# A change to a kernel

A Trainium2 kernel in raw Bass. Each change is traced through the code before it is run; then its result is given, and at the end why.

## The inputs

From the reference program:

~~~python
D_MODEL = 1024
BATCH = 1
SEQ = 128
DEPTH = 2
DEC_BATCH = 1
DEC_SEQ = 512
PAST_LEN = 128
GRID_W = 64
HEAD_DIM = 64
N_HEADS = 8
N_KV_HEADS = 2
ATTN_WIDTH = N_HEADS * HEAD_DIM
KV_WIDTH = N_KV_HEADS * HEAD_DIM
POOL_WIDTH = D_MODEL - ATTN_WIDTH
POOL_WINDOWS = (2, 4, 8, 16)
N_POOL_GROUPS = 4
POOL_GROUP_DIM = POOL_WIDTH // N_POOL_GROUPS
IN_WIDTH = ATTN_WIDTH + 2 * KV_WIDTH + POOL_WIDTH
D_FF = 2816
CONV_WIDTH = 3
Q_BLOCK = 128
ROPE_THETA = 10000.0
EPS = 1e-6
N_MOD = 6
kernel_name = 'hybrid_attn_pool_diffusion_trunk'
_drawn_inputs = setup_inputs
def setup_inputs(seed: int = 0) -> dict:
    key = jax.random.key(seed)
    ks = jax.random.split(key, 24)
    nrm = jax.random.normal
    f32 = jnp.float32
    d = D_MODEL
    return {
        'x_prompt': nrm(ks[0], (BATCH, SEQ, d), f32),
        'x_sample': nrm(ks[1], (DEC_BATCH, DEC_SEQ, d), f32),
        'cache_k': nrm(ks[2], (DEC_BATCH, DEPTH, PAST_LEN, N_KV_HEADS, HEAD_DIM), f32),
        'cache_v': nrm(ks[3], (DEC_BATCH, DEPTH, PAST_LEN, N_KV_HEADS, HEAD_DIM), f32),
        'c': nrm(ks[4], (DEC_BATCH, d), f32),
        'c_ctx': nrm(ks[5], (d,), f32),
        'w_mod': nrm(ks[6], (DEPTH, d, N_MOD * d), f32) * (0.5 * d ** -0.5),
        'b_mod': nrm(ks[7], (DEPTH, N_MOD * d), f32) * 0.01,
        'norm1_g': 1.0 + 0.05 * nrm(ks[8], (DEPTH, d), f32),
        'w_in': nrm(ks[9], (DEPTH, d, IN_WIDTH), f32) * d ** -0.5,
        'q_norm_g': 1.0 + 0.05 * nrm(ks[10], (DEPTH, HEAD_DIM), f32),
        'k_norm_g': 1.0 + 0.05 * nrm(ks[11], (DEPTH, HEAD_DIM), f32),
        'w_pool': nrm(ks[12], (DEPTH, N_POOL_GROUPS, POOL_GROUP_DIM, POOL_GROUP_DIM), f32) * POOL_GROUP_DIM ** -0.5,
        'pool_scale': 1.0 + 0.05 * nrm(ks[13], (DEPTH, POOL_WIDTH), f32),
        'w_out': nrm(ks[14], (DEPTH, d, d), f32) * d ** -0.5,
        'norm2_g': 1.0 + 0.05 * nrm(ks[15], (DEPTH, d), f32),
        'w_up': nrm(ks[16], (DEPTH, d, 2 * D_FF), f32) * d ** -0.5,
        'conv_w': nrm(ks[17], (DEPTH, CONV_WIDTH, 2 * D_FF), f32) * CONV_WIDTH ** -0.5,
        'conv_b': nrm(ks[18], (DEPTH, 2 * D_FF), f32) * 0.01,
        'w_down': nrm(ks[19], (DEPTH, D_FF, d), f32) * D_FF ** -0.5,
        'final_norm_g': 1.0 + 0.05 * nrm(ks[20], (d,), f32),
    }
def setup_inputs(seed=0):
    import zlib
    import numpy as np
    out = dict(_drawn_inputs(seed))
    spreads = {}
    factors = {'cache_k': 8.0,
     'cache_v': 6.665,
     'b_mod': 3.696,
     'q_norm_g': 8.0,
     'pool_scale': 3.926,
     'conv_b': 8.0}
    for name, (base, spread) in spreads.items():
        noise = np.random.default_rng([zlib.crc32(name.encode()), seed]).standard_normal(out[name].shape)
        drawn = base * np.exp(spread * noise) if base else spread * noise
        out[name] = __import__('jax').numpy.asarray(drawn.astype(out[name].dtype))
    for name, factor in factors.items():
        out[name] = (out[name] * factor).astype(out[name].dtype)
    return out
~~~

## The kernel

This version passes the check below. Parts that the changes do not touch are left out, as marked.

~~~python
from contextlib import ExitStack
import numpy as np
import concourse.bass as bass
from concourse import mybir
F32 = mybir.dt.float32
F32R = mybir.dt.float32r
ALU = mybir.AluOpType
ACT = mybir.ActivationFunctionType
AX_X = mybir.AxisListType.X
P = 128
HALF = P // 2
QUAD = 32
# ... lines 13 to 41 left out
def build(nc, x_prompt, x_sample, cache_k, cache_v, c, c_ctx, w_mod, b_mod, norm1_g, w_in,
# ... lines 43 to 46 left out
    T = TP + TS
# ... lines 48 to 51 left out
    AW = D - NPOOL * P
    NH = AW // HD
# ... lines 54 to 57 left out
    NQ = AW // P
# ... lines 59 to 74 left out
    IN_COLUMN = [AW + 2 * KV + P * g for g in range(NPOOL)] + [AW, AW + KV] + [P * t for t in range(NQ)]
    NE = 1 + NQ
    E_TILE = [IN_K] + [IN_Q + t for t in range(NQ)]
# ... lines 78 to 88 left out
        at = 0 if b == 1 else NH // 2
# ... lines 90 to 97 left out
    with ExitStack() as ctx:
        def sb(name, shape, dt=F32, at=ctx):
            return at.enter_context(nc.sbuf_tensor(name, shape, dt))
        def sem(name):
            return ctx.enter_context(nc.semaphore(name))
# ... lines 103 to 130 left out
        rq = sb("rq", [P, 2, NQ * NT * 2])
# ... lines 132 to 139 left out
        with ExitStack() as inputs:
# ... lines 141 to 151 left out
            with ExitStack() as own:
                qk = sb("qk", [P, 3, T], at=own)
                k_rstd = sb("k_rstd", [P, T], at=own)
                keys = sb("keys", [P, T + PAST], at=own)
                q_st = sb("q_st", [P, NH, T], F32R, at=own)
# ... lines 157 to 183 left out
        V_FIN = (2, 44)
        N_ROWS = (114, 88, 52)
        assert 2 * NF == 44 and NK == 8
        def v(L, place, i, n=1):
            return vec[:, L, place[0], ds(place[1] + i, n)]
        s_const, s_rows, s_x = sem("const_loaded"), sem("rows_loaded"), [sem(f"x_loaded{b}") for b in range(5)]
        s_crow = sem("cond_rows_loaded")
        s_vec_t, s_vec = sem("vec_transposed"), sem("vec_ready")
        s_cond, s_eps = sem("cond_ready"), sem("eps_ready")
        s_xt, s_xe, s_xe_dve = sem("x_transposed"), sem("x_evacuated"), sem("x_evacuated_by_vector")
        s_c32, s_c32z = sem("cond_columns_ready"), sem("cond_columns_cleared")
        s_frow, s_fcol, s_fmod = sem("first_rows_copied"), sem("first_columns_done"), sem("first_feature_ready")
        s_fgain, s_fsum = sem("first_gain_ready"), sem("first_columns_summed")
        s_xhat = sem("x_scaled")
        s_raw = [sem(f"w_loaded{i}") for i in range(2)]
        s_whi, s_wlo = sem("w_hi_ready"), sem("w_lo_ready")
        s_lin, s_free = sem("lin_done"), sem("lin_free")
        s_gain, s_mfirst = sem("gain_ready"), sem("first_used")
        s_xsq = sem("x_squares_summed")
        s_mraw = [sem(f"mod_loaded{i}") for i in range(2)]
        s_macc, s_mred, s_mod = sem("mod_accumulated"), sem("mod_reduced"), sem("mod_ready")
        s_mpart = sem("mod_part_summed")
        s_sld, s_second = [sem(f"second_loaded{i}") for i in range(2)], sem("second_used")
        s_srow, s_st = sem("second_rows_copied"), sem("second_transposed")
        s_xupd, s_sq, s_ss, s_ss0 = sem("x_updated"), sem("squares_ready"), sem("squares_summed"), sem("sum_cleared")
        s_stat, s_sd, s_rstd, s_bc = sem("stat_done"), sem("std_ready"), sem("rstd_ready"), sem("rstd_spread")
        s_nt, s_hhi, s_h = sem("normed"), sem("h_hi_ready"), sem("h_ready")
        s_lina, s_xa, s_sqa, s_ssa = sem("lin_a_done"), sem("x_a_updated"), sem("squares_a_ready"), sem("squares_a_summed")
        s_ya, s_yta, s_y7, s_yt7 = sem("y_a_gained"), sem("y_a_transposed"), sem("y_b_gained"), sem("y_b_transposed")
        s_ye7 = sem("y_b_copied")
        s_stata, s_sda, s_rstda, s_bca = sem("stat_a_done"), sem("std_a_ready"), sem("rstd_a_ready"), sem("rstd_a_spread")
        s_nta, s_hhia, s_ha = sem("normed_a"), sem("h_a_hi_ready"), sem("h_a_ready")
        s_qsq, s_qst, s_qsd, s_qrs = sem("qk_squared"), sem("qk_stat"), sem("qk_std"), sem("qk_rstd_ready")
        s_nrq, s_kn, s_shuf = sem("rq_negated"), sem("key_normed"), sem("qk_shuffled")
        s_rp, s_qk = sem("rope_part"), sem("qk_ready")
        s_vf, s_vt, s_val, s_pkt, s_pk = sem("v_copied"), sem("v_transposed"), sem("values_ready"), sem("past_transposed"), sem("past_key_ready")
        s_kt, s_kout = sem("new_key_transposed"), sem("new_key_copied")
        s_past, s_wp = sem("past_loaded"), sem("w_pool_loaded")
        s_out = sem("outputs_written")
# ... lines 223 to 228 stand in the diff
        s_ctr, s_tap, s_silu = sem("conv_centre"), sem("conv_tap"), sem("silu_ready")
        s_act, s_ahi, s_alo = sem("act_ready"), sem("act_hi_ready"), sem("act_lo_ready")
        s_y, s_yt, s_ye, s_yn = sem("y_gained"), sem("y_transposed"), sem("y_copied"), sem("y_normed")
        s_yns = sem("y_normed_by_scalar")
        block = ctx.enter_context(nc.Block())
        w_in_v = [w_in[L].rearrange("(k p) n -> p k n", p=P) for L in range(DEPTH)]
        w_out_v = [w_out[L].rearrange("(k p) n -> p k n", p=P) for L in range(DEPTH)]
        w_up_v = [w_up[L].rearrange("(k p) n -> p k n", p=P) for L in range(DEPTH)]
        w_down_v = [w_down[L].rearrange("(k p) n -> p k n", p=P) for L in range(DEPTH)]
        def unit(C, k):
            return (C - 4) * NK + k
        def mlp_chunks(L, g):
            first = L * N_MOD + 5 + 3 * g
            return [C if C < DEPTH * N_MOD else None for C in range(first, first + 3)]
        def o_place(G):
            _, b, pairs = GROUPS[G]
            at = ((G // 2 + (1 if b == 0 else 0)) % 2) * 512
            src = pair[3][:, at:at + len(pairs) * P].rearrange("p (t c) -> p t c", t=len(pairs))
            return src, (slice(None), slice(pairs[0], pairs[-1] + 1), slice(b * P, (b + 1) * P))
        pooled_place = [lin[2], lin[0], lin[1], lin[2]]
        def turned_place(i):
            return pair[2][:, 0:T] if i < NU - 2 else lin[i % 2]
        def rq_of(sign, i):
            b, h = UNITS[i]
            at = (h // 2 * NT + b) * 2 + h % 2
            return rq[:, sign, at:at + 1]
        def y_place(m):
            return pair[2 + m % 2][:, 0:T]
        def n_copied(b):
            return NK - 2 if b in A_TILES else NK - 1
        def y_rest(b):
            if b in Y_SCALAR:
                return pair[3][:, 512:768] if b in A_TILES else pair[3][:, 768:768 + P]
            at = 768 + Y_VECTOR[1:].index(b) * P if b in B_TILES else 512
            return pair[2][:, at:at + n_rest(b) * P]
        def n_rest(b):
            return NK - n_copied(b)
        def up_result(g, j, s):
            return lin[2 + s if g == 0 and isinstance(j, int) and j == 1 else s]
# ... lines 268 to 403 left out
        def _(pool):
# ... lines 405 to 430 left out
            for L in range(DEPTH):
                if L > 0:
                    pool.wait_ge(s_lin, tile_in(L))
                else:
                    pool.wait_ge(s_mfirst, NK // 2)
                    pool.wait_ge(s_sd, 1)
                    pool.wait_ge(s_xt, NK)
                    pool.wait_ge(s_vec, DEPTH)
                for at in (0, U_P + TP, U_S + TS):
                    pool.memset(u[:, :, at:at + PAD], 0.0).then_inc(s_upad, 1)
                done = L * sum(range(1, NPOOL + 1))
                pool.wait_ge(s_upad, 3 * (L + 1))
                if L == 0:
                    pool.wait_ge(s_const, 16)
                for g in range(NPOOL):
                    pool.wait_ge(s_u, 2 * (L * NPOOL + g + 1))
                    src, lo, hi = u[:, g, :], 0, U_W
                    for r in range(g + 1):
                        left, right = (1, 0) if r == 0 else (2 ** (r - 1), 2 ** (r - 1))
                        lo, hi = lo + left, hi - right
                        dst = tree[:, r % 2, :]
                        if r == 0 and L * NPOOL + g > 0:
                            pool.wait_ge(s_pooled, L * NPOOL + g)
                        if r > 0:
                            pool.wait_ge(s_tstep, done)
                        pool.tensor_tensor(dst[:, lo:hi], src[:, lo - left:hi - left], src[:, lo + right:hi + right],
                                           ALU.add).then_inc(s_tstep, 1)
                        done += 1
                        src = dst
                    pool.wait_ge(s_tstep, done)
                    for s, (at, n) in enumerate(((U_P, TP), (U_S, TS))):
                        for e_, a0 in enumerate((at, at + n - PAD)):
                            pool.tensor_tensor(src[:, a0:a0 + PAD], src[:, a0:a0 + PAD], edge[:, g, s, e_, :],
                                               ALU.mult).then_inc(s_tree, 1)
                for e in range(NE):
                    E = L * NE + e
                    tgt = keys[:, TP + PAST:TP + PAST + TS] if e == 0 else qk[:, e % 3, TP:T]
                    if E > 0:
                        pool.wait_ge(s_qk, E)
                    pool.wait_ge(s_shuf, E + 1)
                    pool.tensor_tensor(rope[:, 1, :], rope[:, 0, :], sin, ALU.mult).then_inc(s_rp, 1)
# ... lines 472 to 477 stand in the diff
                add_halves(2 * L + 1)
                for g in range(NG):
                    def gate(j, L=L, g=g):
                        n = (L * NG + g) * FG + j
                        pool.wait_ge(s_silu, n + 1)
                        pool.wait_ge(s_tap, 8 * n + 8)
                        pool.tensor_tensor(silu_a[:, :], silu_a[:, :], conv[:, 1, :], ALU.mult).then_inc(s_act, 1)
                        pool.wait_ge(s_act, n + 1)
                        pool.tensor_copy(act_hi[:, j, :], silu_a[:, :]).then_inc(s_ahi, 1)
                        pool.wait_ge(s_ahi, n + 1)
                        pool.tensor_tensor(act_lo[:, j, :], silu_a[:, :], act_hi[:, j, :].bitcast(F32),
                                           ALU.subtract).then_inc(s_alo, 1)
                    with pool.Fori(0, FG) as j:
                        gate(j)
                clear_sum(2 * L + 2)
                for m in range(NK - 2):
                    add_squares(2 * L + 2, m)
                add_halves(2 * L + 2)
        @block.scalar
        def _(act_e):
            def hi(n, s, nk):
                act_e.wait_ge(s_raw[s], 16 * slot_loads(n, s))
                if not isinstance(n, int) or n >= 2:
                    act_e.wait_ge(s_lin, n - 1)
                act_e.activation(w_hi[:, s, 0:nk, :], w_raw[:, s, 0:nk, :], ACT.Copy).then_inc(s_whi, 1)
            def slot_loads(n, s):
                return n // 2 + 1 if isinstance(n, int) else (n - s) // 2 + 1
            def hi_own(n):
                s = n % 2
                act_e.wait_ge(s_raw[s], 16 * slot_loads(n, s))
                act_e.activation(own_place(n)[0], w_raw[:, s, 0:NK, :], ACT.Copy).then_inc(s_whi, 1)
            def hi_at(base, i, s, nk):
                act_e.wait_ge(s_raw[s], 16 * (i + (base // 2 + 1)))
                act_e.wait_ge(s_lin, 2 * i + (base + s - 1))
                act_e.activation(w_hi[:, s, 0:nk, :], w_raw[:, s, 0:nk, :], ACT.Copy).then_inc(s_whi, 1)
            def squares(i, upd, m):
                act_e.wait_ge(s_xupd, upd)
                if m >= 2:
                    act_e.wait_ge(s_ss, adds(i - 1) + m - 1)
# ... lines 517 to 590 left out
                                 ACT.Square, accum_out=rtok[:, b:b + 1]).then_inc(s_xsq, 1)
            act_e.wait_ge(s_eps, 2)
            act_e.wait_ge(s_xsq, NT)
            act_e.activation(rtok[:, :], rtok[:, :], ACT.Sqrt, bias=eps[:, 0:1], scale=1.0 / D).then_inc(s_sd, 1)
            for k in XE_SCALAR:
                act_e.wait_ge(s_xt, k + 1)
                act_e.activation(x[:, k, :], pair[k % 2][:, 0:T], ACT.Copy).then_inc(s_xe, 1)
            hi(0, 0, NK)
            for k in range(NK):
                if k == 0 or k % 2 == 1 and k + 1 < NK:
                    f = (k + 1) // 2
                    act_e.wait_ge(s_mfirst, f + 1)
                    if f >= 2:
                        act_e.wait_ge(s_fcol, f - 1)
                    act_e.activation(first_rows[:, f % 2, :], pair[2][:, f % 2 * 512:(f % 2 + 1) * 512], ACT.Copy).then_inc(s_frow, 1)
                if k == 0:
                    for L in range(DEPTH):
                        act_e.wait_ge(s_vec_t, L + 2)
                        for t in range(3):
                            ins = act_e.activation(vec[:, L, t, 0:N_ROWS[t]], pair[L][:, t * P:t * P + N_ROWS[t]], ACT.Copy)
                        ins.then_inc(s_vec, 1)
                    hi(1, 1, NK)
                act_e.wait_ge(*((s_fmod, k + 1) if k < NK - 1 else (s_gain, 1)))
                act_e.wait_ge(s_xhat, k + 1)
                if k >= 2:
                    act_e.wait_ge(s_h, 2 * (k - 1))
                for ci, a, b in SEG:
                    act_e.activation(sq[:, k % 2, a:b], xhat[:, k, a:b], ACT.Identity,
                                     scale=gain[:, 0, 0, ci, k:k + 1],
                                     bias=mod[:, 0, 0, ci, k:k + 1]).then_inc(s_nt, 1)
                act_e.wait_ge(s_nt, 2 * (k + 1))
                act_e.activation(in_hi[:, k, :], sq[:, k % 2, :], ACT.Copy).then_inc(s_hhi, 2)
            for L in range(DEPTH):
                if L == 0:
                    hi_own(tile_in(L) + 2)
                def k_std():
                    act_e.wait_ge(s_qst, L * NE + 1)
                    act_e.activation(k_rstd[:, :], lin[2], ACT.Sqrt, bias=eps[:, 0:1], scale=1.0 / HD).then_inc(s_qsd, 1)
                def q_std():
# ... lines 630 to 638 stand in the diff
                for n in range(N_IN):
                    N = tile_in(L) + n
                    if L == 0 and n == NK + 1:
                        act_e.wait_ge(s_second, NK)
                        act_e.activation(second_rows, pair[3][:, 512:1024], ACT.Copy).then_inc(s_srow, 1)
                    act_e.wait_ge(s_lin, N + 1)
                    e = e_of(n)
                    if e is not None:
                        E = L * NE + e
                        if e >= 2:
                            act_e.wait_ge(s_qst, E - 1)
                        elif L > 0:
                            act_e.wait_ge(s_stat, 2 * L)
                        act_e.activation(sq[:, E % 2, :], lin[n % 2], ACT.Square).then_inc(s_qsq, 1)
# ... lines 653 to 659 stand in the diff
                            act_e.activation(qk[:, e % 3, :], lin[n % 2], ACT.Copy, scale=v(L, V_QG, 0)).then_inc(s_free, 1)
                    elif n == IN_V:
                        act_e.activation(v_feat[:, :], lin[n % 2], ACT.Copy).then_inc(s_free, 1)
                    if N + 2 not in OWN:
                        hi(N + 2, n % 2, NK)
                    if n == IN_K + 1:
                        k_std()
                    if n == IN_Q + 1:
                        act_e.wait_ge(s_vt, L + 1)
                        if L > 0:
                            act_e.wait_ge(s_out, 16 * 2 * L)
                            act_e.wait_ge(s_o, L * NU)
                        act_e.activation(val[:, :, :], pair[2][:, 0:T].rearrange("p (t c) -> p t c", t=NT),
                                         ACT.Copy).then_inc(s_val, 1)
                        act_e.activation(keys[:, TP:TP + PAST], pair[2][:, T:T + P], ACT.Copy).then_inc(s_pk, 1)
                        act_e.wait_ge(s_val, L + 1)
                        act_e.dma_start(new_v[0, L].rearrange("t h d -> t (h d)"), val[:, 0, :]).then_inc(s_out, 16)
                        act_e.wait_ge(s_qk, L * NE + 1)
                        act_e.wait_ge(s_pk, L + 1)
                        for g in range(KV // HD):
                            for a in (g * HALF, (1 - g) * HALF):
                                act_e.activation(k_hi[a:a + HALF, g, :], keys[g * HALF:(g + 1) * HALF, :],
                                                 ACT.Copy).then_inc(s_ks_hi, 1)
                    if n == IN_Q + 2:
                        act_e.wait_ge(s_kt, L + 1)
                        act_e.activation(k_out[:, :], pair[2][:, T:T + P], ACT.Copy).then_inc(s_kout, 1)
                        act_e.wait_ge(s_kout, L + 1)
                        act_e.dma_start(new_k[0, L].rearrange("t h d -> t (h d)"), k_out[:, :]).then_inc(s_out, 16)
                    if IN_Q < n < N_IN - 1:
                        q_hi(n - IN_Q)
                for g in range(NPOOL):
                    act_e.wait_ge(s_pm, L * NPOOL + g + 1)
                    act_e.activation(in_hi[:, NQ + g, :], pooled_place[g], ACT.Copy,
                                     scale=v(L, V_PS, g)).then_inc(s_phi, 1)
                    if g == 1:
                        q_std()
                    if g == 2:
                        act_e.preload_act_table(ACT.Exp)
                for i in range(NU + 4):
                    if i < NU:
                        un = L * NU + i
                        nkeys = P if UNITS[i][0] == 0 else T
                        act_e.wait_ge(s_neg, un + 1)
                        if i >= 3:
                            act_e.wait_ge(s_pt, un - 2)
# ... lines 705 to 714 stand in the diff
                        act_e.wait_ge(s_pt, L * NU + j + 1)
                        if j >= 4:
                            act_e.wait_ge(s_o, L * NU + j - 3)
                        act_e.activation(prob_place[j % 4][:, 0:nkeys], turned_place(j)[:, 0:nkeys], ACT.Copy).then_inc(s_pte, 1)
                    if i - 4 in GROUP_END:
                        src, dst = o_place(GROUP_END[i - 4])
                        act_e.wait_ge(s_o, L * NU + i - 3)
                        act_e.activation(in_hi[dst], src, ACT.Copy).then_inc(s_ohi, 1)
                up = tile_up(L, 0)
                out = tile_out(L)
                act_e.preload_act_table(ACT.Sqrt)
                for m in range(N_OUT - 2):
                    N = out + m
                    act_e.wait_ge(s_lin, N + 1)
                    hi(N + 2, m % 2, NK)
                    squares(2 * L + 1, upd_out(L) + m + 1, m)
                norm(2 * L + 1, L, 1, out + N_OUT - 2, upd_out(L), True, (0, 4))
                act_e.preload_act_table(ACT.Silu)
                for g in range(NG):
                    def up_iter(j, nxt, nk, L=L, g=g):
                        n = (L * NG + g) * FG + j
                        base = tile_up(L, g)
                        for s in range(2):
                            act_e.wait_ge(s_lin, 2 * j + (base + s + 1))
                            if L + g > 0 or not isinstance(j, int) or j > 0:
                                if s == 0:
                                    act_e.wait_ge(s_silu, n)
                                else:
                                    act_e.wait_ge(s_act, n)
                            act_e.activation(conv[:, s, :], up_result(g, j, s), ACT.Identity, bias=v(L, V_CONVB, s * NF + g * FG + j),
                                             scale=v(L, V_TAP[1], s * NF + g * FG + j)).then_inc(s_ctr, 1)
                            if isinstance(nxt, int):
                                if g > 0 or j > 0:
                                    hi(nxt + s, s, nk)
                            else:
                                hi_at(base + 2, j, s, nk)
                        act_e.wait_ge(s_tap, 8 * n + 4)
                        if L + g > 0 or not isinstance(j, int) or j > 0:
                            act_e.wait_ge(s_alo, n)
# ... lines 754 to 805 left out
        def _(dve):
# ... lines 807 to 810 left out
            def o_low(L, G):
                src, dst = o_place(G)
                dve.wait_ge(s_ohi, L * NO + G + 1)
                dve.tensor_tensor(in_lo[dst], src, in_hi[dst].bitcast(F32), ALU.subtract).then_inc(s_olo, 1)
            def lo(n, s, nk):
                dve.wait_ge(s_whi, n + 1)
                if isinstance(n, int) and n in OWN:
                    hi_, lo_ = own_place(n)
                    dve.tensor_tensor(lo_, w_raw[:, s, 0:nk, :], hi_.bitcast(F32), ALU.subtract).then_inc(s_wlo, 1)
                    return
                dve.tensor_tensor(w_lo[:, s, 0:nk, :], w_raw[:, s, 0:nk, :], w_hi[:, s, 0:nk, :].bitcast(F32),
                                  ALU.subtract).then_inc(s_wlo, 1)
# ... lines 823 to 879 left out
            def norm(i, L, which, n, res, C, early, after):
# ... lines 881 to 890 left out
                def low(k, half):
                    for ci, a, b in SEG_A if half == 0 else SEG_B:
# ... lines 893 to 896 left out
                        dve.scalar_tensor_tensor(out=in_lo[:, k, a:b], in0=norm_t[:, k % 2, a:b],
                                                 scalar=mod[:, L, 3 * which, ci, k:k + 1],
                                                 in1=in_hi[:, k, a:b].bitcast(F32),
                                                 op0=ALU.add, op1=ALU.subtract).then_inc(s_ha if half == 0 else s_h, 1)
# ... lines 901 to 983 left out
                       .then_inc(*((s_fmod, 1) if m < NK - 1 else (s_gain, 1)))
            dve.wait_ge(s_bc, 1)
            for k in range(2):
                scaled_x(k)
            lo(0, 0, NK)
            dve.wait_ge(s_vec, 1)
            dve.scalar_tensor_tensor(out=first_gain[:, :], in0=v(0, V_BMOD, NK, NK), scalar=1.0, in1=v(0, V_N1, 0, NK),
                                     op0=ALU.add, op1=ALU.mult).then_inc(s_fgain, 1)
            dve.wait_ge(s_fgain, 1)
            first_mod(0)
            lo(1, 1, NK)
            for k in range(NK):
                if k + 2 < NK:
                    scaled_x(k + 2)
                if k % 2 == 1 and k + 1 < NK:
                    first_mod((k + 1) // 2)
                dve.wait_ge(s_hhi, 2 * (k + 1))
                dve.tensor_tensor(in_lo[:, k, :], sq[:, k % 2, :], in_hi[:, k, :].bitcast(F32), ALU.subtract).then_inc(s_h, 2)
            for L in range(DEPTH):
                def k_norm():
                    dve.wait_ge(s_qsd, 2 * L + 1)
                    dve.reciprocal(k_rstd[:, :], k_rstd[:, :]).then_inc(s_qrs, 1)
                    dve.wait_ge(s_qrs, 2 * L + 1)
                    dve.wait_ge(s_free, L * (N_IN - NPOOL) + 1)
                    for d, a, b in ((keys[:, 0:TP], 0, TP), (keys[:, TP + PAST:], TP, T)):
                        ins = dve.scalar_tensor_tensor(out=d, in0=qk[:, 0, a:b], scalar=v(L, V_KG, 0),
                                                       in1=k_rstd[:, a:b], op0=ALU.mult, op1=ALU.mult)
                    ins.then_inc(s_kn, 1)
                    dve.wait_ge(s_kn, L + 1)
                def q_recip():
                    dve.wait_ge(s_qsd, 2 * L + 2)
                    dve.reciprocal(rq[:, 0, :], rq[:, 0, :]).then_inc(s_qrs, 1)
                    dve.wait_ge(s_qrs, 2 * L + 2)
                    dve.tensor_scalar(rq[:, 1, :], rq[:, 0, :], -1.0, None, ALU.mult).then_inc(s_nrq, 1)
                def shuffle(e):
                    E = L * NE + e
                    if e > 0:
                        dve.wait_ge(s_free, L * (N_IN - NPOOL) + E_TILE[e] - IN_K + 1)
                    if E > 0:
# ... lines 1023 to 1032 stand in the diff
                def window_end(g):
                    dve.wait_ge(s_tree, 4 * (L * NPOOL + g + 1))
                    for at, n in ((U_P, TP), (U_S, TS)):
                        ins = dve.scalar_tensor_tensor(out=u[:, g, at:at + n], in0=tree[:, g % 2, at:at + n],
                                                       scalar=1.0 / WINDOWS[g], in1=u[:, g, at:at + n],
                                                       op0=ALU.mult, op1=ALU.subtract)
                    ins.then_inc(s_pooled, 1)
                def pool_low(g):
                    dve.wait_ge(s_phi, L * NPOOL + g + 1)
                    dve.scalar_tensor_tensor(out=in_lo[:, NQ + g, :], in0=pooled_place[g], scalar=v(L, V_PS, g),
                                             in1=in_hi[:, NQ + g, :].bitcast(F32), op0=ALU.mult,
                                             op1=ALU.subtract).then_inc(s_plo, 1)
                for n in range(N_IN):
                    N = tile_in(L) + n
                    dve.wait_ge(s_lin, N + 1)
                    if n < NPOOL:
                        if n == 0:
                            dve.wait_ge(s_upad, 3 * (L + 1))
                        src = lin[2 if n == 2 else n % 2]
                        dve.tensor_copy(u[:, n, U_P:U_P + TP], src[:, 0:TP]).then_inc(s_u, 1)
                        dve.tensor_copy(u[:, n, U_S:U_S + TS], src[:, TP:T]).then_inc(s_u, 1)
                    if n >= IN_Q:
                        shuffle(e_of(n))
                    if L == 0 or n > 0:
                        lo(N + 2, n % 2, NK)
                    if e_of(n - 1) == 0:
                        k_norm()
                        shuffle(0)
                    if 2 <= n < 2 + NPOOL:
                        window_end(n - 2)
                    if n == IN_Q + 1:
                        for g in range(KV // HD):
                            for i, a in enumerate((g * HALF, (1 - g) * HALF)):
                                dve.wait_ge(s_ks_hi, (L * 2 + g) * 2 + 1)
                                own = slice(g * HALF, (g + 1) * HALF)
                                dve.tensor_tensor(k_lo[a:a + HALF, g, :], keys[own, :], k_hi[own, g, :].bitcast(F32),
                                                  ALU.subtract).then_inc(s_ks, 1)
                    if IN_Q < n < N_IN - 1:
                        q_low(n - IN_Q)
                    if L == 0 and n == N_IN - 1:
                        mod_finish(2)
                        mod_finish(3)
                for g in range(NPOOL):
                    pool_low(g)
                    if g == 1:
                        q_recip()
                for i in range(NU + 1):
                    if i < NU:
                        un = L * NU + i
                        nkeys = P if UNITS[i][0] == 0 else T
                        dve.wait_ge(s_s, un + 1)
                        dve.tensor_reduce(small[:, i % 3, 3:4], lin[i % 2][:, 0:nkeys], AX_X, ALU.max).then_inc(s_max, 1)
                        dve.wait_ge(s_max, un + 1)
                        if i >= 3:
                            dve.wait_ge(s_exp, un - 2)
                        if i == 0:
                            dve.wait_ge(s_nrq, L + 1)
                        dve.tensor_tensor(small[:, i % 3, 0:1], small[:, i % 3, 3:4], rq_of(1, i), ALU.mult)\
                           .then_inc(s_neg, 1)
                    if i > 0:
                        un, j = L * NU + i - 1, (i - 1) % 3
                        nkeys = P if UNITS[i - 1][0] == 0 else T
                        dve.wait_ge(s_exp, un + 1)
                        dve.reciprocal(small[:, j, 2:3], small[:, j, 1:2]).then_inc(s_rec, 1)
# ... lines 1097 to 1106 stand in the diff
                for m in range(N_OUT - 2):
                    N = tile_out(L) + m
                    if m == 0:
                        dve.wait_ge(s_mod, L * N_MOD + 3)
                    residual(N, m % 2, L, 2, m)
                    lo(N + 2, m % 2, NK)
                    if L == 0 and m < 4:
                        for s in range(2):
                            mod_unit(4, 2 * m + s, s)
                    if L == 0 and m == 4:
                        mod_part_sums(4)
                norm(2 * L + 1, L, 1, tile_out(L) + N_OUT - 2, (L, 2), 4 if L == 0 else None, True, (0, 4))
                for g in range(NG):
                    base = tile_up(L, g)
                    A, B, C = mlp_chunks(L, g)
                    def up_iter(j, nxt, nk, chunk=None, j0=0, L=L, g=g, base=base):
                        n = (L * NG + g) * FG + j
                        for s in range(2):
                            dve.wait_ge(s_ctr, 2 * n + s + 1)
                            tap = 4 * (2 * n + s)
                            for r, (t, sh) in enumerate(((0, -1), (2, 1))):
                                for ci, a, b in SEG:
                                    d0, d1 = (a + 1, b) if sh < 0 else (a, b - 1)
                                    if r == 1:
                                        dve.wait_ge(s_tap, tap + ci + 1)
                                    ins = dve.scalar_tensor_tensor(
                                        out=conv[:, s, d0:d1], in0=up_result(g, j, s)[:, d0 + sh:d1 + sh],
                                        scalar=v(L, V_TAP[t], s * NF + g * FG + j), in1=conv[:, s, d0:d1],
                                        op0=ALU.mult, op1=ALU.add).then_inc(s_tap, 1)
                            if isinstance(nxt, int):
                                if g > 0 or j > 0:
                                    lo(nxt + s, s, nk)
                            else:
                                lo(2 * j + (base + 2 + s), s, nk)
                            mod_unit_at(chunk, 2 * j + (s - 2 * j0), s, j - j0, isinstance(j, int) and j == j0 and s == 0)
                    up_iter(0, base + 2, NK, A)
                    up_iter(1, base + 4, NK, A)
                    with dve.Fori(2, 4) as j:
                        up_iter(j, None, NK, A)
# ... lines 1146 to 1197 left out
        def _(pe):
# ... lines 1199 to 1441 left out
            def q_stat(E):
                pe.wait_ge(s_qsq, E + 1)
                if E % NE == 0:
                    ins = product(lin[2], head_ones, sq[:, E % 2, :], True, True)
                else:
                    if E % NE == 1:
                        pe.wait_ge(s_qsd, 2 * (E // NE) + 1)
                    for b in range(NT):
                        c = ((E % NE - 1) * NT + b) * 2
                        ins = pe.matmul(pair[3][:, c:c + 2], sq[:, E % 2, b * P:(b + 1) * P], head_ones[:, 0:P:HD],
                                        start=True, stop=True)
                ins.then_inc(s_qst, 1)
            for L in range(DEPTH):
# ... lines 1455 to 1485 left out
                        pe.wait_ge(s_srow, 1)
                        for t in range(4):
                            ins = pe.transpose(pair[3][:, 512 + t * P:512 + (t + 1) * P], second_rows[:, t * P:(t + 1) * P], ident)
                        ins.then_inc(s_st, 1)
                    if n == IN_Q:
                        pe.wait_ge(s_qsd, 2 * L + 1)
                        pe.wait_ge(s_free, L * (N_IN - NPOOL) + IN_V - IN_K + 1)
                        pe.wait_ge(s_past, 32 * (L + 1))
                        for b in range(NT):
                            pe.transpose(pair[2][:, b * P:(b + 1) * P], v_feat[:, b * P:(b + 1) * P], ident)
                        pe.transpose(pair[2][:, T:T + P], past[:, 0, :], ident).then_inc(s_vt, 1)
                    if n == IN_Q + 2:
                        pe.wait_ge(s_pk, L + 1)
                        pe.wait_ge(s_kn, L + 1)
                        pe.transpose(pair[2][:, T:T + P], keys[:, 0:P], ident).then_inc(s_kt, 1)
                pe.wait_ge(s_wp, 16 * (L + 1))
                pe.wait_ge(s_val, L + 1)
                spare = pair[3][:, 512:512 + P]
                for g in range(NPOOL):
                    pe.wait_ge(s_pooled, L * NPOOL + g + 1)
                    if g == 0:
                        pe.wait_ge(s_kout, L + 1)
                    elif g < 3:
                        pe.wait_ge(s_free, L * (N_IN - NPOOL) + N_IN - 2 + g - IN_K)
                    else:
                        pe.wait_ge(s_plo, L * NPOOL + 1)
                    d = pooled_place[g]
                    pe.matmul(d[:, 0:TP], wp[:, g, :], u[:, g, U_P:U_P + TP], start=True, stop=True)
                    cut = EDGE - TP
                    pe.matmul(d[:, TP:EDGE], wp[:, g, :], u[:, g, U_S:U_S + cut], start=True, stop=True)
                    pe.matmul(d[:, EDGE:T], wp[:, g, :], u[:, g, U_S + cut:U_S + TS], start=True,
                              stop=True).then_inc(s_pm, 1)
                    if g == 1:
                        q_stat(L * NE + NQ)
                def scores(i):
                    b, h = UNITS[i]
                    un = L * NU + i
                    if i < 2:
                        pe.wait_ge(s_plo, L * NPOOL + 2 + i)
# ... lines 1525 to 1531 stand in the diff
                            ins = pe.matmul(lin[i % 2][:, oc:oc + n], q_st[:, h, b * P:(b + 1) * P],
                                            kk[:, h // GRP, kc:kc + n], start=r == 0, stop=r == 1)
                    ins.then_inc(s_s, 1)
                def transpose_prob(i):
                    un = L * NU + i
                    pe.wait_ge(s_prob, un + 1)
                    if i == 0:
                        pe.wait_ge(s_val, L + 1)
                        pe.wait_ge(s_plo, (L + 1) * NPOOL)
                    elif i < NU - 2:
                        pe.wait_ge(s_pte, un)
                    for kt in range(1 if UNITS[i][0] == 0 else NT):
                        ins = pe.transpose(turned_place(i)[:, kt * P:(kt + 1) * P], prob[i % 3][:, kt * P:(kt + 1) * P], ident)
                    ins.then_inc(s_pt, 1)
                def weigh_pair(i, part):
                    b, h = UNITS[i]
                    pos = i // (NH + 2)
                    un = L * NU + i
                    g = h // GRP
                    pe.wait_ge(s_pte, un + 2)
                    if b == 0:
                        if pos > 0:
                            pe.wait_ge(s_olo, L * NO + 2 * pos)
                        c = (pos + 1) % 2 * 512
                    else:
                        if h == 0 and pos > 0:
                            pe.wait_ge(s_olo, L * NO + 2 * pos - 1)
                        if h == 0 and pos == 0:
                            pe.wait_ge(s_qsd, 2 * (L + 1))
                        c = (pos % 2) * 512 + h // 2 * P
                    nkt = 1 if b == 0 else NT
                    for kt in range(min(nkt, 3)) if part == 0 else range(3, nkt):
                        vv = val[:, 0, g * HD:(g + 1) * HD] if b == 0 else \
                            past[:, 1, g * HD:(g + 1) * HD] if kt == 0 else val[:, kt, g * HD:(g + 1) * HD]
                        for side in range(2):
                            ins = pe.matmul(pair[3][side * HALF:(side + 1) * HALF, c:c + P], vv,
                                            prob_place[(i + side) % 4][:, kt * P:(kt + 1) * P],
                                            start=kt == 0, stop=kt == nkt - 1)
                            if kt == nkt - 1:
                                ins.then_inc(s_o, 1)
# ... lines 1572 to 1590 left out
                out_order = list(range(NQ, NK)) + list(range(NQ))
# ... lines 1592 to 1660 left out
~~~

## The check

Each version is built for the chip and then run in the instruction-level simulator with its race detector on. The run must end, and the outputs must be finite and agree with the reference within bounds. A version can fail by a data race, a semaphore race, a deadlock, NaN or inf, wrong values, a read of memory that it has not written, or a refusal by the build. The simulator fills memory that was never written with NaN and refuses most reads of bytes that still belong to an earlier tile.

## Change 1, to the kernel above

~~~diff
--- before.py
+++ after.py
@@ -223,6 +223,8 @@
         s_upad, s_u, s_tree, s_tstep, s_pooled = sem("pads_cleared"), sem("u_ready"), sem("window_sums"), sem("tree_step"), sem("pooled")
         s_pm, s_phi, s_plo = sem("pool_mixed"), sem("pool_hi"), sem("pool_lo")
         s_qs_hi, s_qs, s_ks_hi, s_ks = sem("query_hi"), sem("query_split"), sem("key_hi"), sem("keys_split")
+        s_qp_hi, s_qp = sem("late_query_hi"), sem("late_query_split")
+        NS = NQ - 2
         s_first, s_const0 = [sem(f"first_loaded{i}") for i in range(8)], sem("ident_loaded")
         s_s, s_max, s_neg, s_exp, s_rec, s_prob = sem("scores_done"), sem("max_ready"), sem("neg_max_ready"), sem("exp_done"), sem("reciprocal_ready"), sem("prob_ready")
         s_pt, s_pte, s_o, s_ohi, s_olo = sem("prob_transposed"), sem("prob_t_ready"), sem("head_done"), sem("o_hi"), sem("o_lo")
@@ -472,6 +474,17 @@
                     pool.tensor_tensor(tgt, tgt, cos, ALU.mult).then_inc(s_rp, 1)
                     pool.wait_ge(s_rp, 2 * E + 2)
                     pool.tensor_tensor(tgt, tgt, rope[:, 1, :], ALU.add).then_inc(s_qk, 1)
+                    if e > NS:
+                        pool.wait_ge(s_qk, E + 1)
+                        for i in range(2):
+                            a, o = i * HALF, (1 - i) * HALF
+                            H = 2 * (L * (NQ - NS) + e - 1 - NS) + i
+                            pool.tensor_copy(q_st[a:a + HALF, 2 * (e - 1) + i, :], qk[a:a + HALF, e % 3, :]).then_inc(s_qp_hi, 1)
+                            pool.wait_ge(s_qp_hi, H + 1)
+                            pool.tensor_tensor(q_st[o:o + HALF, 2 * (e - 1) + i, :], qk[a:a + HALF, e % 3, :],
+                                               q_st[a:a + HALF, 2 * (e - 1) + i, :].bitcast(F32),
+                                               ALU.subtract).then_inc(s_qp, 1)
+                            pool.wait_ge(s_qp, H + 1)
                 clear_sum(2 * L + 1)
                 for m in range(NK - 2):
                     add_squares(2 * L + 1, m)
@@ -630,9 +643,9 @@
                     act_e.wait_ge(s_qst, (L + 1) * NE)
                     act_e.activation(rq[:, 0, :], pair[3][:, 0:NQ * NT * 2], ACT.Sqrt, bias=eps[:, 1:2],
                                      scale=1.0 / (HD * SCALE ** 2)).then_inc(s_qsd, 1)
-                def q_hi(e, heads=(0, 1)):
+                def q_hi(e):
                     act_e.wait_ge(s_qk, L * NE + e + 1)
-                    for i in heads:
+                    for i in range(2):
                         a = i * HALF
                         act_e.activation(q_st[a:a + HALF, 2 * (e - 1) + i, :], qk[a:a + HALF, e % 3, :],
                                          ACT.Copy).then_inc(s_qs_hi, 1)
@@ -653,7 +666,7 @@
                         if e == 3:
                             act_e.wait_ge(s_kn, L + 1)
                         elif e > 3:
-                            act_e.wait_ge(s_qs, 2 * (L * NQ + e - 3))
+                            act_e.wait_ge(s_qs, 2 * (L * NS + e - 3))
                         if e == 0:
                             act_e.activation(qk[:, 0, :], lin[n % 2], ACT.Copy).then_inc(s_free, 1)
                         else:
@@ -705,10 +718,6 @@
                         act_e.activation(prob[i % 3][:, 0:nkeys], lin[i % 2][:, 0:nkeys], ACT.Exp,
                                          bias=small[:, i % 3, 0:1], scale=rq_of(0, i),
                                          accum_out=small[:, i % 3, 1:2]).then_inc(s_exp, 1)
-                        if i in (0, 1):
-                            q_hi(3, (i,))
-                        if i in (3, 4):
-                            q_hi(NQ, (i - 3,))
                     if 2 <= i < NU + 2:
                         j = i - 2
                         nkeys = P if UNITS[j][0] == 0 else T
@@ -1023,10 +1032,10 @@
                         dve.wait_ge(s_rp, 2 * E)
                     latent = keys[:, TP + PAST:] if e == 0 else qk[:, e % 3, TP:T]
                     dve.stream_shuffle(rope[:, 0, :], latent, [(i + 16) % 32 for i in range(32)]).then_inc(s_shuf, 1)
-                def q_low(e, heads=(0, 1)):
-                    for i in heads:
+                def q_low(e):
+                    for i in range(2):
                         a, o = i * HALF, (1 - i) * HALF
-                        dve.wait_ge(s_qs_hi, 2 * (L * NQ + e - 1) + i + 1)
+                        dve.wait_ge(s_qs_hi, 2 * (L * NS + e - 1) + i + 1)
                         dve.tensor_tensor(q_st[o:o + HALF, 2 * (e - 1) + i, :], qk[a:a + HALF, e % 3, :],
                                           q_st[a:a + HALF, 2 * (e - 1) + i, :].bitcast(F32),
                                           ALU.subtract).then_inc(s_qs, 1)
@@ -1097,10 +1106,6 @@
                         dve.wait_ge(s_rec, un + 1)
                         dve.tensor_scalar(prob[j][:, 0:nkeys], prob[j][:, 0:nkeys],
                                           small[:, j, 2:3], None, ALU.mult).then_inc(s_prob, 1)
-                    if i in (2, 3):
-                        q_low(3, (i - 2,))
-                    if i in (4, 5):
-                        q_low(NQ, (i - 4,))
                     if i - 5 in GROUP_END:
                         o_low(L, GROUP_END[i - 5])
                 o_low(L, NO - 1)
@@ -1525,7 +1530,10 @@
                         pe.wait_ge(s_ks, 4 * (L + 1))
                     else:
                         pe.wait_ge(s_exp, un - 1)
-                    pe.wait_ge(s_qs, 2 * L * NQ + h + 1)
+                    if h < 2 * NS:
+                        pe.wait_ge(s_qs, 2 * L * NS + h + 1)
+                    else:
+                        pe.wait_ge(s_qp, 2 * L * (NQ - NS) + h - 2 * NS + 1)
                     runs = ((0, 0, 2 * P),) if b == 0 else tuple((TP + a, a, e - a) for a, e in HALVES)
                     for kc, oc, n in runs:
                         for r, kk in enumerate((k_hi, k_lo)):
~~~

### Trace

1. The hunks, in order.
- Semaphores: adds `s_qp_hi`, `s_qp` and `NS = NQ - 2`.
- Pool rope loop: for `e > NS`, adds a copy into `q_st` and a subtract into `q_st`, reading slot `e % 3` of `qk`.
- Scalar `q_hi`: loses its `heads` argument.
- Scalar Q evacuation: the wait on `s_qs` counts `L * NS` instead of `L * NQ`.
- Scalar softmax loop: removes `q_hi(3, ...)` and `q_hi(NQ, ...)`.
- Vector `q_low`: loses `heads`, and its `s_qs_hi` wait uses `NS`.
- Vector softmax loop: removes the matching `q_low` calls.
- PE `scores`: waits on `s_qs` for `h < 2 * NS`, else on `s_qp`.

2. Constants. `AW` = 512, P = 128, so `NQ` = 4, `NE` = 5, `NS` = 2. `IN_COLUMN` lists four pool groups, K, V and four Q tiles: `N_IN` = 10, `IN_K` = 4, `IN_V` = 5, `IN_Q` = 6. T = 640. Pool's `e > NS` selects e = 3 and 4, heads `2 * (e - 1) + i` = 4, 5 and 6, 7.

3. Do the remaining early calls make exactly the heads that PE takes from `s_qs`? `if IN_Q < n < N_IN - 1` gives n = 7 and 8, so `q_hi(1)`, `q_hi(2)` and `q_low(1)`, `q_low(2)`: heads 0 to 3, four increments of each semaphore per layer. Vector waits for `2 * (L * NS + e - 1) + i + 1`: L = 0, e = 1 gives 1, 2; e = 2 gives 3, 4; L = 1 gives 5 to 8. Scalar is the only raiser, in that order. PE waits for `2 * L * NS + h + 1`: 1 to 4, then 5 to 8. The counts agree.

4. Late counts. `H = 2 * (L * (NQ - NS) + e - 1 - NS) + i`: L = 0, e = 3 gives 0, 1; e = 4 gives 2, 3; L = 1 gives 4 to 7. Pool waits for `H + 1` on both new semaphores. PE waits for `2 * L * 2 + h - 4 + 1`: heads 4 to 7 take 1 to 4, then 5 to 8. Only Pool raises them, and each raise is followed by its wait, so no other increment can satisfy a wait early.

5. Is `qk` complete when Pool reads it, prompt columns included? Scalar writes all of `qk[:, e % 3, :]` and raises `s_free`. Vector's `shuffle(e)` waits for `L * (N_IN - NPOOL) + E_TILE[e] - IN_K + 1`: for e = 3, `E_TILE` is 8 and L = 0 gives 5, the fifth evacuation after K, V, Q0, Q1. The shuffle raises `s_shuf`, on which Pool waits. Columns TP onwards are Pool's own rope result, and the new `pool.wait_ge(s_qk, E + 1)` follows that add. Both producers are ordered, even with the Q7 cores running apart.

6. Hi before lo inside `q_st`: the copy writes partitions `a`, the wait on `s_qp_hi` follows, then the subtract reads those partitions and writes `o`. For i = 1, a = 64 and o = 0. The Trainium skill's GPSIMD page warns that consecutive Pool instructions do not order different cores; the wait on the completion semaphore is what it asks for, and it is there. PE waits on the subtract's increment, which follows that wait, so both halves are landed.

7. Are the Pool operands legal? All are SBUF, start at partitions 0 or 64, and span 64. Pool already writes split values by `tensor_copy(act_hi...)` and a subtract with `.bitcast(F32)`. What is new is operands starting at partition 64, and an output starting 64 partitions from the inputs. The Trainium skill gives core k its native 16 partitions for `tensor_tensor`, and does not say that input and output must share a start. Vector's `q_low` uses the same shift, though that is another engine. No printed line shows a refusal; this remains the doubt.

8. Can a `qk` slot be overwritten before its reader is done? Slot 1 holds e = 1, then e = 4. Scalar at e = 4 waits for `2 * (L * NS + 1)`: 2 at L = 0, both subtracts of `q_low(1)`; 6 at L = 1, also both. Slot 0 goes from the key to e = 3 behind `s_kn`, unchanged. At the next layer slots 0 and 1 are refilled after a layer 1 `s_lin`. PE issues those products after layer 0's `scores`, which wait for `s_qp` 4, so Pool's reads are over.

9. `q_st` written earlier than before: can PE still read the previous layer's heads 4 to 7? Layer 1's Pool write needs layer 1's shuffle, which needs a layer 1 `s_free` from a layer 1 `s_lin`. PE matmuls complete in program order, after layer 0's scores. Closed for `q_st` itself. Whether another buffer from the left-out allocation lines shares those bytes at layer 0 is not printed; heads 0 to 3 of the tensor were already written during the input tiles, but that does not settle the higher columns.

10. Removed waits. `q_hi(3)` and `q_hi(NQ)` carried Scalar waits on `s_qk`; `q_low` carried Vector waits on `s_qs_hi`. The neighbouring instructions have their own: Exp waits on `s_neg`, the transposed copy on `s_pt`, the probability scaling on `s_rec`, `o_low` on `s_ohi`. Later reuse of `qk` or `q_st` space follows all scores, and PE's scores wait on Pool through `s_qp`. No remaining printed reader leaned on the removed waits.

11. Could Pool block itself or others? At e = 3 it has already raised `s_rp` and `s_qk`, so Vector's `shuffle(4)`, whose wait is `s_rp` at `2 * E` = 8 for L = 0, can proceed while Pool splits. Pool's new waits concern only its own instructions. Of PE's own work, its wait on `s_qp` needs the Q tiles and other products, all issued earlier on its queue. Scalar at e = 4 needs `q_low(1)` from n = 7. No cycle forms. Two more semaphores bring the printed list to about 120 against the 256 on the core, of which some are reserved.

12. Values: same rounding into F32R, same residual, same heads; the partition placement `a`/`o` matches the old code, so the products see the same split.

13. Weighing. The riskiest new access is Pool's subtract from one half of the partitions into the other, read by PE; `pool.wait_ge(s_qp_hi, H + 1)` and PE's `s_qp` wait order it. Counters agree in both layers. What remains is legality of the shifted Pool output and unseen aliasing at layer 0, neither shown to fail. The forecast is a pass.

Verdict before the run: it passes the check (chance of passing: 82 in 100).

### Result

The version passed the check. It also gave the right result on a Trainium2 chip.

## Why change 1 passed

A near version failed with a data race:

~~~text
RaceCondition: Serialization hazard (Pool instruction with Q7 core 0 reading SBUF partitions 64-79 then Pool instruction with Q7 core 4 reading SBUF partitions 64-79): the earlier instruction is Pool instruction #53 and engine Pool is only synchronized with Pool instructions through #52 when the current instruction issues; two Q7 cores both reading, or both writing, the same 16 SBUF partitions at the same time can corrupt data and hang the Pool engine (seen on trn2 hardware). Make the Pool engine wait for the earlier instruction's completion before it issues the current one.
Earlier instruction:
[cut]
~~~

From that version to this one:

~~~diff
--- before.py
+++ after.py
@@ -485,4 +485,5 @@
                                                q_st[a:a + HALF, 2 * (e - 1) + i, :].bitcast(F32),
                                                ALU.subtract).then_inc(s_qp, 1)
+                            pool.wait_ge(s_qp, H + 1)
                 clear_sum(2 * L + 1)
                 for m in range(NK - 2):
~~~

The weak place is the last subtract of a late query tile on Pool. With i = 1 its inputs `qk[a:a + HALF, e % 3, :]` and `q_st[a:a + HALF, ...]` start at partition 64, so core 0 reads partitions 64-79. A Pool instruction over all 128 partitions gives 64-79 to core 4. The next such instruction after the e = 3 split is the rope product `pool.tensor_tensor(rope[:, 1, :], rope[:, 0, :], sin, ALU.mult)` of e = 4.

Its own waits, on `s_qk` and `s_shuf`, do not cover the subtract, which raises only `s_qp`. The line that does is `pool.wait_ge(s_qp, H + 1)`, in its place after the subtract.

The near version differs only by lacking that line. Its message reports core 0, then core 4, reading partitions 64-79, with Pool synchronized only through #52 when the earlier instruction is #53. That fits the i = 1 subtract, whose preceding copy is waited for through `s_qp_hi`; the exact pair is likely, as the message names no lines. The deciding rule, that two cores must not read the same 16 partitions at once, comes from the message; counting cores from the operand's start partition is a settled fact.

The trace in hindsight. The forecast was right, but no step named the deciding hazard. Step 4 came nearest: "each raise is followed by its wait" includes the needed line, used there only for counting. Step 6 closed the read-after-write inside `q_st`, and step 13 credited the `s_qp_hi` wait and PE's `s_qp` wait; neither orders the last subtract before the next full-width Pool read.

Step 11 is false in "about 120": the printed semaphores come to 134 with the two new ones. The other counts hold on recounting.

The pass settles step 7's doubt on the shifted Pool output and, by the right result on the chip, step 9's doubt on aliasing in these runs. Step 9 rested on left-out allocation lines. Step 12's "same rounding" across engines was assumed.

To carry over. When work moves to Pool on operands starting at partition 64, check that Pool waits for that instruction's completion before its next instruction over all 128 partitions in which another core reads, or writes, the same 16 partitions as it does, even where no data passes between them.
